# A change to a kernel

A Trainium2 kernel in raw Bass. Each change is traced through the code before it is run; then its result is given, and at the end why.

## The inputs

From the reference program:

~~~python
D_MODEL = 1024
BATCH = 1
SEQ = 512
DEPTH = 1
CHUNK = 64
CONV_DIM = D_MODEL // 2
CONV_WIDTH = 31
N_HEADS = 8
HEAD_DIM = 64
ATT_DIM = N_HEADS * HEAD_DIM
QBLOCK = 128
D_FF = ((8 * D_MODEL + 3 * 256 - 1) // (3 * 256)) * 256
EPS = 1e-6
IN_COLS = 2 * CONV_DIM + 3 * ATT_DIM + 2 * D_MODEL
MOBA_HEADS = D_MODEL // 128
MOBA_WIDTH = MOBA_HEADS * HEAD_DIM
DIFF_HEADS = D_MODEL // 256
DIFF_QK_WIDTH = DIFF_HEADS * 2 * HEAD_DIM
DIFF_VDIM = 2 * HEAD_DIM
DIFF_WIDTH = DIFF_HEADS * DIFF_VDIM
MIX_WIDTH = MOBA_WIDTH + DIFF_WIDTH
IN_WIDTH = 4 * MOBA_WIDTH + 2 * DIFF_QK_WIDTH + 2 * DIFF_WIDTH
MOBA_BLOCK = 256
MOBA_TOPK = 3
MOBA_QCHUNK = 32
DIFF_QBLOCK = 128
NORM_EPS = 1e-6
NEG_INF = -1e30
_drawn_inputs = setup_inputs
def setup_inputs(seed=0):
    out = dict(first_inputs(seed))
    for name, value in second_inputs(seed + 1).items():
        if name != "x":
            out[name + "_2"] = value
    return out
def setup_inputs(seed=0):
    import zlib
    import numpy as np
    out = dict(_drawn_inputs(seed))
    spreads = {}
    factors = {'conv_ln_b': 4.366,
     'b_conv_branch': 2.746,
     'norm_g_2': 7.524,
     'moba_q_norm_2': 8.0,
     'moba_k_norm_2': 8.0,
     'diff_q_norm_2': 8.0,
     'diff_k_norm_2': 8.0,
     'lambda_q1_2': 8.0,
     'lambda_k1_2': 6.279,
     'lambda_q2_2': 5.84,
     'lambda_k2_2': 8.0,
     'diff_subln_2': 8.0}
    for name, (base, spread) in spreads.items():
        noise = np.random.default_rng([zlib.crc32(name.encode()), seed]).standard_normal(out[name].shape)
        drawn = base * np.exp(spread * noise) if base else spread * noise
        out[name] = __import__('jax').numpy.asarray(drawn.astype(out[name].dtype))
    for name, factor in factors.items():
        out[name] = (out[name] * factor).astype(out[name].dtype)
    return out
~~~

## The kernel

This version passes the check below. Parts that the changes do not touch are left out, as marked.

~~~python
from contextlib import ExitStack
import numpy as np
import concourse.bass as bass
from concourse import mybir
F32 = mybir.dt.float32
F32R = mybir.dt.float32r
BF16 = mybir.dt.bfloat16
ALU = mybir.AluOpType
ACT = mybir.ActivationFunctionType
AX = mybir.AxisListType
P = 128
T = 512
D = 1024
KC = D // P
TB = T // P
CONV = 512
CC = CONV // P
TAPS = 31
FF = 2816
FC = FF // P
# ... lines 21 to 23 left out
UNIT = KC * P
U_GLU, U_V, U_QK, U_LO, U_STEP = 0, 8, 12, 20, 24
U_AT, U_WO, U_UP, U_DN = 40, 44, 52, 96
U_Q2, U_VG, U_W2, UNITS = 120, 136, 152, 160
DN_UNITS = 3
DN_CHUNKS = (8, 8, 6)
# ... lines 30 to 39 left out
class Steps:
    def __init__(self, eng, sem):
        self.eng, self.sem, self.base, self.k, self.i, self.per = eng, sem, 0, 0, None, 0
# ... lines 43 to 49 left out
    def enter(self, i, per, first=0):
        self.i, self.per = i, per
        self.base += self.k - first * per
        self.first, self.k = first, 0
# ... lines 54 to 57 left out
def two_layer_block(nc, xT, vecs, wstream, outT):
    with ExitStack() as ctx:
# ... lines 60 to 70 left out
        ones = place("ones", [P, P], F32)
        ident = place("ident", [P, P], F32)
# ... lines 73 to 80 left out
        a_hi = place("a_hi", [P, KC, T], F32R)
        a_lo = place("a_lo", [P, KC, T], F32R)
        b_hi = place("b_hi", [P, KC, T], F32R)
        b_lo = place("b_lo", [P, KC, T], F32R)
        w_raw = place("w_raw", [P, 4, UNIT], F32)
        w_hi = place("w_hi", [P, 2, UNIT], F32R)
# ... lines 87 to 135 left out
        sq_m = put("sq_m", [P, KC, T], F32)
# ... lines 137 to 141 left out
        wx_hi = put("wx_hi", [P, 2, UNIT], F32R)
        wx_lo = put("wx_lo", [P, 2, UNIT], F32R)
        put = arena_map(at["b_hi"])
        wy_hi = put("wy_hi", [P, 2, UNIT], F32R)
        wy_lo = put("wy_lo", [P, 2, UNIT], F32R)
# ... lines 147 to 153 left out
        sq_f = put("sq_f", [P, KC, T], F32)
        put = arena_map()
        sq_f2 = put("sq_f2", [P, KC, T], F32)
# ... lines 157 to 198 left out
        ps = ctx.enter_context(nc.psum_tensor("ps", [P, 8, 512], F32))
# ... lines 200 to 204 left out
        hi_ready, lo_ready, units_done = sem("hi_ready"), sem("lo_ready"), sem("units_done")
# ... lines 206 to 208 left out
        sq_ready, acc_ready, stat_ready, var_ready, std_ready = (
            sem("sq_ready"), sem("acc_ready"), sem("stat_ready"), sem("var_ready"), sem("std_ready"))
# ... lines 211 to 244 left out
        def chunk(buf, j):
            if isinstance(j, int):
                return buf[:, j, :]
            return buf[:, bass.ds(j, 1), :].rearrange("p a n -> p (a n)")
# ... lines 249 to 295 left out
        def _(sp_eng):
# ... lines 297 to 309 left out
            def load(n4):
                for k in range(4):
                    sp_eng.wait_ge(lo_ready, n4 * 4 + (k - 3))
                    sp_eng.dma_start(w_raw[:, k:k + 1, :],
                                     wstream[bass.ds(n4 * 4 + k, 1)].rearrange("a p n -> p a n")
                                     ).then_inc(raw_loaded[k], 16)
            with sp_eng.Fori(1, U_WO // 4 + 1) as n4:
                load(n4)
            sp_eng.wait_ge(m1_ready, KC)
            sp_eng.dma_start(resid[:, :, :], xT).then_inc(x_again, 16)
            with sp_eng.Fori(U_WO // 4 + 1, UNITS // 4) as n4:
                load(n4)
# ... lines 322 to 326 left out
        def _(pe):
            def products(out, s_hi, s_lo, m_hi, m_lo, first=False, last=False):
                pe.matmul(out, s_hi, m_hi, start=first, stop=False, skip_group_check=True)
                pe.matmul(out, s_hi, m_lo, start=False, stop=False, skip_group_check=True)
                return pe.matmul(out, s_lo, m_hi, start=False, stop=last, skip_group_check=True)
            def unit_tile(n, slot, bank, m_hi, m_lo, chunks=KC, at_chunk=0, first=True, last=True, fresh=None, late=None, middle=None):
                pe.wait_ge(lo_ready, n + 1)
                for c in range(chunks):
# ... lines 335 to 341 left out
                    mm = products(ps[:, bank, :], w_hi[:, slot, w], w_lo[:, slot, w],
                                  m_hi[:, at_chunk + c, :], m_lo[:, at_chunk + c, :],
                                  first=first and c == 0, last=last and c == chunks - 1)
                mm.then_inc(units_done, 1)
            def four_tiles(i, u0, t0, m_hi, m_lo, fresh=None, late=None):
                for k in range(4):
# ... lines 348 to 359 stand in the diff
            def first_four(u0, t0, m_hi, m_lo, x_hi, x_lo, fresh):
                def weights(k, c):
                    w = slice(c * P, (c + 1) * P)
                    return (w_hi[:, k, w], w_lo[:, k, w]) if k < 2 else (x_hi[:, k - 2, w], x_lo[:, k - 2, w])
                def piece(k, c):
                    mm = products(ps[:, FIRST_BANKS[k], :], *weights(k, c), m_hi[:, c, :], m_lo[:, c, :],
                                  first=c == 0, last=c == KC - 1)
                    if c == KC - 1:
                        mm.then_inc(units_done, 1)
                pe.wait_ge(tile_drained, CREDIT + t0)
                for c in range(KC):
# ... lines 371 to 377 stand in the diff
                        piece(k, c)
# ... lines 379 to 385 stand in the diff
                    pe.wait_ge(lo_ready, u0 + u + 1)
                    for kk in range(2):
                        c = 2 * u + kk
                        for b in range(TB):
                            tok = slice(b * P, (b + 1) * P)
                            w = slice(kk * 512, (kk + 1) * 512)
                            mm = products(ps[:, b, :], a_hi[:, c, tok], a_lo[:, c, tok],
                                          w_hi[:, u % 2, w], w_lo[:, u % 2, w], first=c == 0, last=c == KC - 1)
                    mm.then_inc(units_done, 1)
            pe.wait_ge(consts, CONSTS)
            for c in range(KC):
# ... lines 397 to 400 left out
                mm = products(ps[:, 0, :], w_hi[:, 0, w], w_lo[:, 0, w], a_hi[:, c, :], a_lo[:, c, :],
                              first=c == 0, last=c == KC - 1)
            mm.then_inc(units_done, 1)
            for k in range(1, 4):
                if k == 3:
                    spread(r_exp0, 0)
                unit_tile(k, k % 2, k, a_hi, a_lo, middle=(lambda: total(sq_x, 1)) if k == 2 else None)
            for n in range(4, 8):
                pe.wait_ge(tile_drained, CREDIT + (n - 3 if n < 6 else 1))
                unit_tile(n, n % 2, GLU_BANKS[n], a_hi, a_lo)
            pe.wait_ge(tile_drained, CREDIT + 6)
            token_tiles(U_V)
            def scores(h):
# ... lines 414 to 416 left out
                for j in (0, 1, 3, 2):
                    o = Z_COL[j]
                    key = slice(j * P, (j + 1) * P)
                    products(z[:, o:o + (TB - j) * P], k_hi[rows, key], k_lo[rows, key], q_hi[rows, j * P:T], q_lo[rows, j * P:T],
                             first=j != 3)
# ... lines 422 to 463 left out
            def half_tile(n, side, bank, m_hi, m_lo, at_chunk, chunks=range(CC)):
                for c in chunks:
                    w = slice((side * CC + c) * P, (side * CC + c + 1) * P)
                    mm = products(ps[:, bank, :], w_hi[:, n % 2, w], w_lo[:, n % 2, w], m_hi[:, at_chunk + c, :], m_lo[:, at_chunk + c, :],
                                  first=c == 0, last=c == CC - 1)
                return mm
            def conv_unit(i):
                n = gate_unit(12 + i) + 1
                pe.wait_ge(lo_ready, n + 1)
# ... lines 473 to 476 left out
                half_tile(n, 1, 0, c_hi, c_lo, 0).then_inc(units_done, 1)
# ... lines 478 to 483 left out
            def conv_square_sum():
                pe.wait_ge(att_drained, 1)
                for c in range(CC):
                    pe.wait_ge(sq_ready, KC + c + 1)
# ... lines 488 to 495 left out
            for g in range(4):
                pe.wait_ge(tile_drained, CREDIT + (T_QK + 6, T_QK + 7, T_QK + 8, T_G + 2)[g])
                unit_tile(U_LO + g, g % 2, LO_BANKS[g], a_hi, a_lo)
# ... lines 499 to 518 left out
            for u in range(4):
                n = U_AT + u
                pe.wait_ge(lo_ready, n + 1)
                if u == 0:
                    for side in range(2):
                        half_tile(n, side, AT_BANKS[side], b_hi, b_lo, CC, range(CC - 1))
                    pe.wait_ge(att_drained, HEADS)
                if u == 3:
                    pe.wait_ge(split_lo, KC + CC + 1)
                chunks = range(CC - 1, CC) if u == 0 else range(CC)
                half_tile(n, 0, AT_BANKS[2 * u], b_hi, b_lo, CC, chunks).then_inc(att_tiles, 1)
# ... lines 530 to 537 stand in the diff
            first_four(U_UP, T_UP, b_hi, b_lo, wx_hi, wx_lo, 2 * KC + CC)
            total(sq_m, 3)
            unit_tile(U_UP + 4, 0, 0, b_hi, b_lo)
            spread(r_exp2, 2)
            unit_tile(U_UP + 5, 1, 1, b_hi, b_lo)
            for k in (2, 3):
                pe.wait_ge(tile_drained, 4 + T_UP + k + 1)
                unit_tile(U_UP + 4 + k, k % 2, k, b_hi, b_lo)
            with pe.Fori(2, FC // 2) as i:
                four_tiles(i, U_UP, T_UP, b_hi, b_lo)
            pe.wait_ge(split_lo, 3 * KC + CC + 16)
            with pe.Fori(0, 2) as i:
                for k in range(4):
                    pe.wait_ge(tile_drained, i * 4 + (T_DN + k + 1))
                    for r in range(DN_UNITS):
                        if k == 0 and r == 2:
                            pe.wait_ge(split_lo, 3 * KC + CC + FC)
# ... lines 555 to 562 stand in the diff
            x2 = 3 * KC + CC + FC
            first_four(U_Q2, T_Q2, a_hi, a_lo, wy_hi, wy_lo, x2)
            total(sq_f2, 5)
            unit_tile(U_Q2 + 4, 0, 0, a_hi, a_lo)
            spread(r_exp3, 4)
            unit_tile(U_Q2 + 5, 1, 1, a_hi, a_lo)
            for k in (2, 3):
                pe.wait_ge(tile_drained, 4 + T_Q2 + k + 1)
                unit_tile(U_Q2 + 4 + k, k % 2, k, a_hi, a_lo)
            def query_half(u, half):
                n, bank = U_Q2 + u, 0 if u % 2 else 7
                if half == 0:
                    pe.wait_ge(tile_drained, CREDIT + T_Q2 + (u - 1 if u > 9 else 8))
                    pe.wait_ge(row_copied, 3)
                    pe.wait_ge(lo_ready, n + 1)
                for k in range(4 * half, 4 * half + 4):
                    w = slice(k * P, (k + 1) * P)
                    mm = products(ps[:, bank, :], w_hi[:, n % 2, w], w_lo[:, n % 2, w], a_hi[:, k, :], a_lo[:, k, :],
                                  first=k == 0, last=k == KC - 1)
                if half:
                    mm.then_inc(units_done, 1)
# ... lines 584 to 586 left out
            def square_sums(first, last):
                for u in range(first, last):
# ... lines 589 to 594 left out
                    pe.matmul(out, sel, sq_high(u), start=u % KC == 0, stop=False, skip_group_check=True)
                    mm = pe.matmul(out, sel, sq_lo[:, u % KC, :], start=False, stop=u % KC == KC - 1, skip_group_check=True)
# ... lines 597 to 609 left out
            def value_half(c, half):
# ... lines 611 to 613 left out
                if half == 0:
# ... lines 615 to 620 left out
                    pe.wait_ge(lo_ready, n + 1)
                for k in range(4 * half, 4 * half + 4):
                    w = slice(k * P, (k + 1) * P)
                    mm = products(ps[:, v_bank(c), :], w_hi[:, n % 2, w], w_lo[:, n % 2, w], a_hi[:, k, :], a_lo[:, k, :],
                                  first=k == 0, last=k == KC - 1)
                if half:
                    mm.then_inc(units_done, 1)
# ... lines 628 to 704 left out
            def gate_half(c, half):
# ... lines 706 to 708 left out
                if half == 0:
# ... lines 710 to 713 left out
                    pe.wait_ge(lo_ready, n + 1)
                for k in range(4 * half, 4 * half + 4):
                    w = slice(k * P, (k + 1) * P)
                    mm = products(ps[:, GATE_BANK, :], w_hi[:, n % 2, w], w_lo[:, n % 2, w], a_hi[:, k, :], a_lo[:, k, :],
                                  first=k == 0)
                if half:
                    mm.then_inc(units_done, 1)
# ... lines 721 to 730 left out
            def out_chunks(t, first, last):
                high, low = (wo_hi[t - 2], wo_lo[t - 2]) if t in (2, 3) else (w_hi[:, t % 2, :], w_lo[:, t % 2, :])
                if first == 0:
                    pe.wait_ge(lo_ready, U_W2 + t + 1)
                for n in range(first, last):
# ... lines 736 to 738 left out
                    mm = products(ps[:, W2_BANKS[t], :], high[:, w], low[:, w], b_hi[:, j, :], b_lo[:, j, :],
                                  first=n == 0, last=n == KC - 1)
                if last == KC:
                    mm.then_inc(units_done, 1)
# ... lines 743 to 826 left out
        def _(act):
            A = Steps(act, act_step)
            def split_weights(n4, k, width=UNIT):
                act.wait_ge(raw_loaded[k], (n4 + 1) * 16)
                if not (isinstance(n4, int) and n4 * 4 + k < 2):
                    act.wait_ge(units_done, n4 * 4 + (k - 1))
                act.activation(w_hi[:, k % 2, 0:width], w_raw[:, k, 0:width], ACT.Copy).then_inc(hi_ready, 1)
            def ahead(n4, k, width=UNIT):
                split_weights(n4 if k < 2 else n4 + 1, (k + 2) % 4, width)
# ... lines 836 to 838 left out
            def split_first(u, k, hi):
                act.wait_ge(raw_loaded[k], (u // 4 + 1) * 16)
                act.activation(hi, w_raw[:, k, :], ACT.Copy).then_inc(hi_ready, 1)
            def split_next(u, k):
                act.wait_ge(raw_loaded[k], (u // 4 + 2) * 16)
                act.wait_ge(units_done, u + k + 1)
                act.activation(w_hi[:, k, :], w_raw[:, k, :], ACT.Copy).then_inc(hi_ready, 1)
            def row(q, dst):
                act.wait_ge(row_ready, q + 1)
                act.activation(dst[:, :], ps[:, 7, :], ACT.Copy).then_inc(row_copied, 1)
            act.preload_act_table(ACT.Sqrt)
            act.wait_ge(gain_loaded, 16)
            for c in range(KC):
                act.wait_ge(x_loaded[c], 16)
                act.activation(a_hi[:, c, :], resid[:, c, :], ACT.Copy, scale=col("g_mix_pre", c)).then_inc(split_hi, 1)
                if c == 0:
                    act.wait_ge(half_loaded, 16)
                    act.activation(w_hi[:, 0, 0:UNIT // 2], w_raw[:, 0, 0:UNIT // 2], ACT.Copy).then_inc(half_hi, 1)
                if c == 2:
                    act.wait_ge(raw_loaded[0], 16)
                    act.activation(w_hi[:, 0, UNIT // 2:], w_raw[:, 0, UNIT // 2:], ACT.Copy).then_inc(half_hi, 1)
            split_weights(0, 1)
            for c in range(KC):
                act.activation(sq_x[:, c, :], resid[:, c, :], ACT.Square).then_inc(sq_ready, 1)
# ... lines 863 to 880 left out
            def split_unit(n):
                split_weights(n // 4, n % 4)
# ... lines 883 to 914 left out
            def head_out(h):
                rows = slice(64 * (h % 2), 64 * (h % 2) + 64)
                act.wait_ge(av_ready, h + 1)
                act.activation(b_hi[rows, CC + h // 2, :], ps[rows, 7, :], ACT.Copy).then_inc(att_hi_done, 1)
# ... lines 919 to 927 left out
            def conv_squares():
                act.wait_ge(stage_lo, 4)
                for c in range(CC):
                    act.wait_ge(conv_y, c + 1)
                    act.activation(LN_SQ[c], conv_acc[:, c, :], ACT.Square).then_inc(sq_ready, 1)
# ... lines 933 to 966 left out
            for h in range(1, HEADS):
# ... lines 968 to 1005 left out
                split_unit(U_STEP + 2 * h + 3)
# ... lines 1007 to 1013 left out
            for t in range(KC):
                if t % 2 == 0:
                    split_unit(U_AT + 2 + t // 2)
                act.wait_ge(x_new, t + 1)
                act.activation(a_hi[:, t, :], ps[:, AT_BANKS[t], :], ACT.Copy).then_inc(split_hi, 1)
# ... lines 1019 to 1038 stand in the diff
            row(2, scale_row)
            def up_pair(i, kk):
                act.wait_ge(tile_drained, i * 4 + (CREDIT + T_UP + 2 * kk + 1))
                act.activation(up_s[:, kk, :], up_g[:, kk, :], ACT.Silu).then_inc(sig_ready, 1)
                act.wait_ge(x_new, i * 2 + (2 * KC + kk + 1))
                act.activation(chunk(h_hi, i * 2 + kk), up_h[:, kk, :], ACT.Copy).then_inc(split_hi, 1)
            ahead(U_UP // 4 + 1, 0)
            up_pair(0, 0)
            ahead(U_UP // 4 + 1, 1)
            up_pair(0, 1)
            up_pair(1, 0)
            ahead(U_UP // 4 + 1, 2)
            ahead(U_UP // 4 + 1, 3)
            up_pair(1, 1)
            with act.Fori(2, FC // 2) as i:
                for kk in range(2):
                    ahead(i + U_UP // 4, 2 * kk)
# ... lines 1056 to 1070 stand in the diff
            row(4, scale_row)
            def square_q(u):
                act.wait_ge(tile_drained, CREDIT + T_Q2 + u + 1)
                if u >= KC:
                    act.wait_ge(ssq_ready, 1)
                y = y_qk[:, y_of(u), :]
                act.activation(sq_high(u), y, ACT.Square)
                act.activation(sq_q[:, u % KC, :], y, ACT.Square).then_inc(sq2_hi, 1)
            def split_out(t):
                n, k = U_W2 + t, t % 4
                act.wait_ge(raw_loaded[k], (n // 4 + 1) * 16)
                if t >= 4:
                    act.wait_ge(units_done, n - 3 if t < 6 else n - 1)
                dst = wo_hi[t - 2][:, :] if t < 4 else w_hi[:, k % 2, :]
                act.activation(dst, w_raw[:, k, :], ACT.Copy).then_inc(hi_ready, 1)
# ... lines 1086 to 1141 left out
            def square_out(c):
                act.wait_ge(raw_copied, c // 2 + 1)
                act.activation(d_sq[:, :], att2[:, 0, :], ACT.Square).then_inc(dsq_ready, 1)
# ... lines 1145 to 1149 left out
            def high_mixed(c):
# ... lines 1151 to 1154 left out
                act.activation(b_hi[:, chunk_of(c), :], att2[:, c % 2, :], ACT.Copy).then_inc(split_hi, 1)
# ... lines 1156 to 1245 left out
        def _(dve):
# ... lines 1247 to 1258 left out
            def newton(y, v, t):
# ... lines 1260 to 1263 left out
                V.do(ts(t, t, -0.5, ALU.mult, 1.5, ALU.add))
# ... lines 1265 to 1267 left out
            def norm(q, count, r_exp):
                var, t, r = (ps[:, 6, n * TB:(n + 1) * TB] for n in (1, 2, 3))
                y = ncol[:, 1, :]
                dve.wait_ge(stat_ready, q + 1)
                ts(var, ps[:, 6, 0:TB], 1.0 / count, ALU.mult, EPS, ALU.add).then_inc(var_ready, 1)
# ... lines 1273 to 1278 left out
                V.wait()
                V.do(dve.scalar_tensor_tensor(out=r, in0=t, scalar=1.5, in1=y, op0=ALU.add, op1=ALU.mult))
                V.wait()
                dve.tensor_copy(r_exp[:, :, :], r.rearrange("p (b o) -> p b o", o=1).to_broadcast([P, TB, P])
                                ).then_inc(rexp_ready, 1)
# ... lines 1284 to 1293 stand in the diff
                dve.wait_ge(half_hi, n + 1)
                low(w_lo[:, 0, w], w_raw[:, 0, w], w_hi[:, 0, w]).then_inc(half_lo, 1)
            for c in range(KC):
                dve.wait_ge(split_hi, c + 1)
                low_scaled(a_lo[:, c, :], resid[:, c, :], col("g_mix_pre", c), a_hi[:, c, :]).then_inc(split_lo, 1)
                if c in (0, 2):
                    half_low(c // 2)
            for c in range(1, KC):
                add_square(sq_x, 0, c)
            norm(0, D, r_exp0)
            dve.wait_ge(row_copied, 1)
            def drain(dst, t, u, bank):
                dve.wait_ge(units_done, u + 1)
                tt(dst, ps[:, bank, :], scale_row[:, :], ALU.mult).then_inc(tile_drained, 1)
            dve.wait_ge(consts, CONSTS)
            dve.wait_ge(vec_loaded, 16)
            def some_taps(first, last):
                for n in range(first, last):
# ... lines 1312 to 1314 left out
                    acc = conv_acc[:, c, :]
                    if k == 0:
                        V.wait()
                        V.do(ts(part, src, w, ALU.mult, col("conv_b", c), ALU.add))
                    elif k == 1:
                        V.do(ts(part, src, w, ALU.mult))
                    else:
                        V.wait(back=1)
                        V.do(dve.scalar_tensor_tensor(out=acc if k == TAPS - 1 else part, in0=src, scalar=w, in1=part,
                                                      op0=ALU.mult, op1=ALU.add))
# ... lines 1325 to 1327 left out
            def glu_drain(n):
                dst = glu_b if n % 2 else glu_a
                drain(dst[:, n // 2 % 2, :], n, n, GLU_BANKS[n])
# ... lines 1331 to 1333 left out
            def qk_drain(n):
                dst = k_raw if n % 2 else q_raw
                drain(dst[:, n // 2, :], None, U_QK + n, QK_BANKS[n % 2])
            def gate_drain(g):
                dst = g_lo8[:, g, :] if g < KC else g_hi8[:, g - KC, :]
                drain(dst, None, gate_unit(g), LO_BANKS[g] if g < 4 else 0)
# ... lines 1340 to 1347 left out
            def softplus(h):
# ... lines 1349 to 1351 left out
                dve.scalar_tensor_tensor(out=sp[:, :], in0=z_of(h), scalar=0.0, in1=soft[:, :],
                                         op0=ALU.max, op1=ALU.add).then_inc(sp_ready, 1)
# ... lines 1354 to 1356 left out
            def head_low(h):
                rows = slice(64 * (h % 2), 64 * (h % 2) + 64)
                dve.wait_ge(att_hi_done, h + 1)
                low(b_lo[rows, CC + h // 2, :], ps[rows, 7, :], b_hi[rows, CC + h // 2, :]).then_inc(att_drained, 1)
            def centre():
                dve.wait_ge(mean_ready, 1)
                for c in range(CC):
                    dve.scalar_tensor_tensor(out=conv_acc[:, c, :], in0=ps[:, 0, :], scalar=-1.0 / CONV, in1=conv_acc[:, c, :],
                                             op0=ALU.mult, op1=ALU.add).then_inc(conv_y, 1)
            def conv_variance():
                dve.wait_ge(mean_ready, 2)
                ts(ln_v, ps[:, 7, :], 1.0 / CONV, ALU.mult, EPS, ALU.add).then_inc(ln_var, 1)
# ... lines 1369 to 1379 left out
            def conv_silu(c):
                dve.wait_ge(conv_sig, c + 1)
                dve.scalar_tensor_tensor(out=conv_acc[:, c, :], in0=conv_acc[:, c, :], scalar=col("ln_b", c), in1=CONV_E[c],
                                         op0=ALU.add, op1=ALU.mult).then_inc(conv_act, 1)
# ... lines 1384 to 1386 left out
            def lambda_sums():
# ... lines 1388 to 1390 left out
                dve.tensor_reduce(small[:, 0:2], lam_prod[:, :, :], AX.X, ALU.add).then_inc(lam_sum, 1)
            def conv_drain(t):
                if t % 2 == 0:
                    dve.wait_ge(conv_tiles, t // 2 + 1)
                else:
                    dve.wait_ge(units_done, gate_unit(12 + t // 2) + 2)
                dve.wait_ge(sig_ready, CC + t + 1)
                dve.scalar_tensor_tensor(out=m1_of(t), in0=ps[:, 0 if t % 2 else 7, :], scalar=col("b_branch", t), in1=g_lo8[:, t, :],
                                         op0=ALU.add, op1=ALU.mult).then_inc(m1_ready, 1)
# ... lines 1400 to 1410 left out
            for b in range(TB):
                dve.wait_ge(units_done, U_V + 4)
# ... lines 1413 to 1469 left out
            def att_merge(t):
# ... lines 1471 to 1473 left out
                else:
                    dve.wait_ge(units_done, U_AT + t // 2 + 1)
# ... lines 1476 to 1478 left out
                tt(x, x, m1_of(t), ALU.add).then_inc(x_new, 1)
            def att_low(t):
                dve.wait_ge(split_hi, KC + CC + t + 1)
                low(a_lo[:, t, :], ps[:, AT_BANKS[t], :], a_hi[:, t, :]).then_inc(split_lo, 1)
            for t in range(KC):
                att_merge(t)
                if t:
                    att_low(t - 1)
            att_low(KC - 1)
# ... lines 1488 to 1495 stand in the diff
                dve.wait_ge(row_ready, q + 1)
                dve.wait_ge(tile_drained, CREDIT + (T_UP if q == 1 else T_Q2))
                def lows(c):
                    dve.wait_ge(split_hi, n_hi + c + 1)
                    low_scaled(dst_lo[:, c, :], resid[:, c, :], col(gain_next, c), dst_hi[:, c, :]).then_inc(split_lo, 1)
                for c in range(KC):
                    V.do(tt(src[:, c, :], src[:, c, :], ps[:, 7, :], ALU.mult))
                    V.wait()
                    dve.scalar_tensor_tensor(out=resid[:, c, :], in0=src[:, c, :], scalar=col(gain_post, c),
                                             in1=resid[:, c, :], op0=ALU.mult, op1=ALU.add).then_inc(x_new, 1)
                    if c:
                        lows(c - 1)
                lows(KC - 1)
                for c in range(1, KC):
                    add_square(sq, n_sq, c)
                norm(q + 1, D, r_exp)
                dve.wait_ge(row_copied, (q + 1) // 2 + 1)
            copy_tiles(mix, sq_m, KC + CC)
            dve.wait_ge(x_again, 16)
            new_residual(1, mix, sq_m, 2 * KC + CC, "g_mix_post", "g_ffn_pre", b_hi, b_lo, 2 * KC + CC, r_exp2)
            def up_pairs(i, banks):
                for kk in range(2):
                    j = i * 2 + kk
                    drain(up_g[:, kk, :], None, i * 4 + (U_UP + 2 * kk), banks[2 * kk])
                    drain(up_u[:, kk, :], None, i * 4 + (U_UP + 2 * kk + 1), banks[2 * kk + 1])
# ... lines 1521 to 1524 left out
                    low(chunk(h_lo, j), up_h[:, kk, :], chunk(h_hi, j)).then_inc(split_lo, 1)
            up_pairs(0, FIRST_BANKS)
            with dve.Fori(1, FC // 2) as i:
# ... lines 1528 to 1537 left out
            for k in range(4):
                drain(y_qk[:, y_of(k), :], None, U_Q2 + k, FIRST_BANKS[k])
            def query_drain(u):
                bank = u % 4 if u < KC else 0 if u % 2 else 7
                drain(y_qk[:, y_of(u), :], None, U_Q2 + u, bank)
            def row_variance(n):
                dve.wait_ge(ssq_ready, n + 1)
                ts(ps[0:32, ROWS_V[n], :], ps[0:32, ROWS_U[n], :], 1.0 / 64, ALU.mult, EPS, ALU.add).then_inc(rows_var, 1)
# ... lines 1546 to 1564 left out
            def value_drain(c):
                if c >= KC:
                    return
                dve.wait_ge(units_done, v_unit(c) + 1)
# ... lines 1569 to 1649 left out
            def gate2_drain(c):
                if c >= KC:
                    return
                dve.wait_ge(units_done, g_unit(c) + 1)
# ... lines 1654 to 1675 left out
            def root(c):
# ... lines 1677 to 1684 left out
                dve.scalar_tensor_tensor(out=att2[:, 0, :], in0=d_sq[:, :], scalar=1.5, in1=d_y[:, :],
                                         op0=ALU.add, op1=ALU.mult).then_inc(d_final, 1)
# ... lines 1687 to 1747 left out
            for t in range(KC):
                dve.wait_ge(units_done, U_W2 + t + 1)
                tt(out_sb[:, t, :], ps[:, W2_BANKS[t], :], resid[:, t, :], ALU.add).then_inc(out_ready, 1)
        @block.gpsimd
        def _(pool):
            def low_weights(n4, k, width=UNIT):
                pool.wait_ge(hi_ready, n4 * 4 + (k + 1))
                pool.tensor_tensor(w_lo[:, k % 2, 0:width], w_raw[:, k, 0:width], w_hi[:, k % 2, 0:width].bitcast(F32),
                                   ALU.subtract).then_inc(lo_ready, 1)
            def ahead(n4, k, width=UNIT):
                low_weights(n4 if k < 2 else n4 + 1, (k + 2) % 4, width)
            pool.memset(ones[:, :], 1.0).then_inc(consts, 1)
            pool.memset(ident[:, :], 0.0).then_inc(consts, 1)
# ... lines 1761 to 1786 left out
            pool.sem_inc(lo_ready, 1)
# ... lines 1788 to 1791 left out
            def low_unit(n):
                low_weights(n // 4, n % 4)
# ... lines 1794 to 1799 left out
            def conv_clamp(c):
                pool.wait_ge(conv_y, CC + c + 1)
                pool.tensor_scalar(CONV_E[c], conv_acc[:, c, :], col("ln_b", c), -80.0, ALU.add, ALU.max).then_inc(conv_clamped, 1)
            for n in (18, 19, 20):
                low_unit(n)
            soft_low(0)
            for n in (21, 22, 23):
                low_unit(n)
            clamp(0)
            low_unit(24)
            clamp(1)
            low_unit(25)
            clamp(2)
            low_unit(26)
            clamp(3)
            low_unit(27)
            soft_low(1)
            for h in range(1, HEADS):
# ... lines 1818 to 1823 left out
                low_unit(U_STEP + 2 * h + 2)
                if h == 2:
                    conv_clamp(2)
                    conv_clamp(3)
                if h + 1 < HEADS:
                    soft_low(h + 1)
                low_unit(U_STEP + 2 * h + 3)
# ... lines 1831 to 1843 stand in the diff
            for r in range(4):
                ahead(U_DN // 4, r, DN_CHUNKS[(r + 2) % 3] * P)
            pool.memset(sel_f[:, :, :], 0.0).then_inc(pool_step, 1)
            ahead(U_DN // 4 + 1, 0, DN_CHUNKS[0] * P)
            pool.wait_ge(pool_step, 1)
            pool.affine_select(out=sel_f[:, :, :].rearrange("p j (h f) -> p j h f", h=2),
                               in_=sel_f[:, :, :].rearrange("p j (h f) -> p j h f", h=2),
                               compare_op=ALU.not_equal, fill=1.0, base=0, pattern=[[-2, 16], [-1, 2], [0, 64]],
                               channel_multiplier=1).then_inc(pool_step, 1)
# ... lines 1853 to 1864 stand in the diff
            pool.memset(rows_lo[:, :].bitcast(F32), 0.0).then_inc(rows_zeroed, 1)
            pool.wait_ge(dist_ready, 1)
            pool.affine_select(out=dist[:, :], in_=dist[:, :], compare_op=ALU.is_ge, fill=NEG, base=T - P,
                               pattern=[[-1, T]], channel_multiplier=1).then_inc(dist_ready, 1)
            def square_low(u):
# ... lines 1870 to 1873 left out
            def hold():
                held.wait()
                held.do(pool.tensor_tensor(small[:, 28:29], small[:, 26:27], small[:, 27:28], ALU.add))
            def low_of(out, in0, high):
                return pool.tensor_tensor(out, in0, high.bitcast(F32), ALU.subtract)
            def stage_qk(c):
# ... lines 1880 to 1882 left out
                for n, (dst, src, hi) in enumerate(((q2_lo, j, q2_hi), (k2_lo, KC + j, k2_hi))):
                    pool.wait_ge(qk2_hi, 2 * c + n + 1)
                    hold()
                    low_of(dst[:, :], y_qk[:, src, :], hi[:, :]).then_inc(qk2_lo, 1)
# ... lines 1887 to 1898 left out
            def mixed_low(c):
                j = chunk_of(c)
                pool.wait_ge(split_hi, 4 * KC + CC + FC + c + 1)
                hold()
                low_of(b_lo[:, j, :], att2[:, c % 2, :], b_hi[:, j, :]).then_inc(mixed_ready, 1)
            held.do(pool.memset(small[:, 26:28], 0.0))
            def low_out(t):
                n, k = U_W2 + t, t % 4
                hi, lo = (wo_hi[t - 2][:, :], wo_lo[t - 2][:, :]) if t in (2, 3) else (w_hi[:, k % 2, :], w_lo[:, k % 2, :])
                pool.wait_ge(hi_ready, n + 1)
                pool.tensor_tensor(lo, w_raw[:, k, :], hi.bitcast(F32), ALU.subtract).then_inc(lo_ready, 1)
# ... lines 1910 to 1949 left out
            for c in range(0, KC - 2, 2):
# ... lines 1951 to 1960 left out
                if c + 5 < KC:
                    low_unit(v_unit(c + 5))
                gate_clamp(c + 3)
                mixed_low(c + 1)
                if c + 4 < KC - 1:
                    low_unit(g_unit(c + 4))
# ... lines 1967 to 1977 left out
def _stream(w_in, w_conv_branch, w_att_branch, w_out, w_up, w_down, w_in_2, w_out_2):
# ... lines 1979 to 1988 left out
    g = list(t[20:36])
    tc, ta = tiles(w_conv_branch), tiles(w_att_branch)
    cb = [np.concatenate([tc[2 * i], tc[2 * i + 1]], axis=1) for i in range(4)]
    ab = [np.concatenate([ta[2 * i], ta[2 * i + 1]], axis=1) for i in range(4)]
# ... lines 1993 to 2006 stand in the diff
    w2 = list(tiles(w_out_2))
    units = glu + v + qk + g + ab + wo + up + dn + q2 + vg2 + w2
    assert len(units) == UNITS
    return np.ascontiguousarray(np.stack(units))
# ... lines 2011 to 2036 left out
~~~

## The check

Each version is built for the chip and then run in the instruction-level simulator with its race detector on. The run must end, and the outputs must be finite and agree with the reference within bounds. A version can fail by a data race, a semaphore race, a deadlock, NaN or inf, wrong values, a read of memory that it has not written, or a refusal by the build. The simulator fills memory that was never written with NaN and refuses most reads of bytes that still belong to an earlier tile.

## Change 1, to the kernel above

~~~diff
--- before.py
+++ after.py
@@ -348,12 +348,15 @@
                     pe.wait_ge(tile_drained, i * 4 + (t0 + k + 1))
                     unit_tile(i * 4 + (u0 + k), k % 2, k, m_hi, m_lo, fresh=fresh if k == 0 else None,
                               late=late if k == 0 else None)
+            def total_part(sq, c, first, last):
+                for b in range(TB):
+                    mm = pe.matmul(ps[:, 6, b:b + 1], sq[:, c, b * P:(b + 1) * P], ones[:, 0:1],
+                                   start=first and b == 0, stop=last, skip_group_check=True)
+                if last:
+                    mm.then_inc(stat_ready, 1)
             def total(acc, n):
                 pe.wait_ge(acc_ready, n)
-                for b in range(TB):
-                    mm = pe.matmul(ps[:, 6, b:b + 1], acc[:, 0, b * P:(b + 1) * P], ones[:, 0:1],
-                                   start=b == 0, stop=True, skip_group_check=True)
-                mm.then_inc(stat_ready, 1)
+                total_part(acc, 0, True, True)
             def extra(count, src):
                 for _ in range(count):
                     pe.matmul(ps[:, 5, :], tri[:, :], src, start=True, stop=True, skip_group_check=True)
@@ -371,7 +374,7 @@
                     pe.wait_ge(split_lo, fresh + c + 1)
                     for k in range(4 if c < 5 else 2):
                         if c == 0:
-                            pe.wait_ge(lo_ready, u0 + k + 1)
+                            pe.wait_ge(lo_ready, u0 + (k + 2) % 4 + 1)
                         piece(k, c)
                 for k in (2, 3):
                     for c in range(5, KC):
@@ -379,7 +382,7 @@
             def spread(r_exp, q):
                 pe.wait_ge(rexp_ready, q + 1)
                 for b in range(TB):
-                    mm = pe.matmul(ps[:, 7, b * P:(b + 1) * P], r_exp[:, b, :], ident[:, :], start=True, stop=True)
+                    mm = pe.transpose(ps[:, 7, b * P:(b + 1) * P], r_exp[:, b, :], ident[:, :])
                 mm.then_inc(row_ready, 1)
             def token_tiles(u0):
                 for u in range(4):
@@ -530,8 +533,11 @@
                 half_tile(n, 1, AT_BANKS[2 * u + 1], b_hi, b_lo, CC, chunks).then_inc(units_done, 1)
             with pe.Fori(0, 2) as i:
                 four_tiles(i, U_WO, T_WO, a_hi, a_lo, fresh=KC + CC)
+            pe.wait_ge(acc_ready, 2)
+            total_part(sq_m, 0, True, False)
             extra(4, a_hi[:, 0, :])
-            total(sq_m, 2)
+            pe.wait_ge(sq_ready, 2 * KC + CC)
+            total_part(sq_m, KC - 1, False, True)
             extra(6, a_hi[:, 0, :])
             spread(r_exp2, 1)
             extra(15, a_hi[:, 0, :])
@@ -555,8 +561,11 @@
                         m = DN_UNITS * k + r
                         unit_tile(i * 12 + (U_DN + m), m % 2, k, h_hi, h_lo, chunks=DN_CHUNKS[r],
                                   at_chunk=8 * r, first=r == 0, last=r == DN_UNITS - 1)
+            pe.wait_ge(acc_ready, 4)
+            total_part(sq_f, 0, True, False)
             extra(4, h_hi[:, 12, :])
-            total(sq_f, 4)
+            pe.wait_ge(sq_ready, 4 * KC + CC)
+            total_part(sq_f, KC - 1, False, True)
             extra(6, h_hi[:, 12, :])
             spread(r_exp3, 3)
             extra(15, h_hi[:, 12, :])
@@ -1019,20 +1028,23 @@
                 if t + 2 < KC:
                     high_gate(t + 2)
             act.preload_act_table(ACT.Sqrt)
-            with act.Fori(0, 2) as i:
-                for k in range(4):
-                    act.wait_ge(units_done, i * 4 + (U_WO + k + 1))
-                    act.activation(chunk(sq_m, i * 4 + k), ps[:, k, :], ACT.Square).then_inc(sq_ready, 1)
-                    ahead(i + U_WO // 4, k)
-            def new_residual(q, n_new, dst, gain, sq, later):
+            for j in range(KC):
+                act.wait_ge(units_done, U_WO + j + 1)
+                act.activation(sq_m[:, j, :], ps[:, j % 4, :], ACT.Square).then_inc(sq_ready, 1)
+                if j < 6:
+                    split_unit(U_WO + j + 2)
+                if j == 5:
+                    split_first(U_UP, 0, wx_hi[:, 0, :])
+                    split_first(U_UP, 1, wx_hi[:, 1, :])
+                if j >= 6:
+                    split_unit(U_UP + j - 4)
+            def new_residual(q, n_new, dst, gain, sq):
                 std(q)
-                for u, k, hi in later:
-                    split_first(u, k, hi)
                 for c in range(KC):
                     act.wait_ge(x_new, n_new + c + 1)
                     act.activation(dst[:, c, :], resid[:, c, :], ACT.Copy, scale=col(gain, c)).then_inc(split_hi, 1)
                     act.activation(sq[:, c, :], resid[:, c, :], ACT.Square).then_inc(sq_ready, 1)
-            new_residual(1, KC, b_hi, "g_ffn_pre", sq_m, ((U_UP, 2, wx_hi[:, 0, :]), (U_UP, 3, wx_hi[:, 1, :])))
+            new_residual(1, KC, b_hi, "g_ffn_pre", sq_m)
             split_next(U_UP, 0)
             split_next(U_UP, 1)
             std(2)
@@ -1056,15 +1068,20 @@
                     ahead(i + U_UP // 4, 2 * kk + 1)
                     up_pair(i, kk)
             act.preload_act_table(ACT.Sqrt)
-            with act.Fori(0, 2) as i:
-                for k in range(4):
-                    for r in range(DN_UNITS):
-                        m = DN_UNITS * k + r
-                        if r == 2:
-                            act.wait_ge(units_done, i * 12 + (U_DN + m + 1))
-                            act.activation(chunk(sq_f, i * 4 + k), ps[:, k, :], ACT.Square).then_inc(sq_ready, 1)
-                        ahead(i * 3 + (U_DN // 4 + m // 4), m % 4, DN_CHUNKS[(r + 2) % 3] * P)
-            new_residual(3, 2 * KC + FC, a_hi, "g_2", sq_f2, ((U_Q2, 2, wy_hi[:, 0, :]), (U_Q2, 3, wy_hi[:, 1, :])))
+            for j in range(KC):
+                for r in range(DN_UNITS):
+                    m = DN_UNITS * j + r
+                    if r == 2:
+                        act.wait_ge(units_done, U_DN + m + 1)
+                        act.activation(sq_f[:, j, :], ps[:, j % 4, :], ACT.Square).then_inc(sq_ready, 1)
+                    if m < 22:
+                        ahead(U_DN // 4 + m // 4, m % 4, DN_CHUNKS[(r + 2) % 3] * P)
+                    if m == 21:
+                        split_first(U_Q2, 0, wy_hi[:, 0, :])
+                        split_first(U_Q2, 1, wy_hi[:, 1, :])
+                    if m >= 22:
+                        split_unit(U_Q2 + m - 20)
+            new_residual(3, 2 * KC + FC, a_hi, "g_2", sq_f2)
             split_next(U_Q2, 0)
             split_next(U_Q2, 1)
             std(4)
@@ -1284,10 +1301,10 @@
                 if q in (0, 4):
                     dve.tensor_copy(ncol[:, 2, :], r)
             dve.sem_inc(tile_drained, CREDIT)
-            def add_square(sq, n_sq, c):
+            def add_square(sq, n_sq, c, last=KC - 1):
                 dve.wait_ge(sq_ready, n_sq + c + 1)
                 V.wait()
-                add = V.do if c < KC - 1 else (lambda x: x.then_inc(acc_ready, 1))
+                add = V.do if c < last else (lambda x: x.then_inc(acc_ready, 1))
                 add(tt(sq[:, 0, :], sq[:, 0, :], sq[:, c, :], ALU.add))
             def half_low(n):
                 w = slice(n * UNIT // 2, (n + 1) * UNIT // 2)
@@ -1488,8 +1505,8 @@
             def copy_tiles(dst, sq, n_sq):
                 for j in range(KC):
                     dve.wait_ge(sq_ready, n_sq + j + 1)
-                    if j:
-                        add_square(sq, n_sq, j)
+                    if 0 < j < KC - 1:
+                        add_square(sq, n_sq, j, last=KC - 2)
                     dve.tensor_copy(dst[:, j, :], ps[:, j % 4, :]).then_inc(tile_drained, 1)
             def new_residual(q, src, sq, n_sq, gain_post, gain_next, dst_hi, dst_lo, n_hi, r_exp):
                 norm(q, D, r_exp)
@@ -1831,13 +1848,12 @@
             def low_first(u, k, hi, lo):
                 pool.wait_ge(hi_ready, u + k + 1)
                 pool.tensor_tensor(lo, w_raw[:, k, :], hi.bitcast(F32), ALU.subtract).then_inc(lo_ready, 1)
-            with pool.Fori(U_AT // 4, U_UP // 4) as n4:
-                for k in range(4):
-                    ahead(n4, k)
-            for k in (2, 3):
-                low_first(U_UP, k, wx_hi[:, k - 2, :], wx_lo[:, k - 2, :])
-            for k in (2, 3):
-                ahead(U_UP // 4, k)
+            for n in range(U_AT + 2, U_UP):
+                low_unit(n)
+            for k in (0, 1):
+                low_first(U_UP, k, wx_hi[:, k, :], wx_lo[:, k, :])
+            for n in range(U_UP + 2, U_UP + 6):
+                low_unit(n)
             with pool.Fori(U_UP // 4 + 1, U_DN // 4) as n4:
                 for k in range(4):
                     ahead(n4, k)
@@ -1853,12 +1869,12 @@
             ahead(U_DN // 4 + 1, 1, DN_CHUNKS[1] * P)
             pool.wait_ge(pool_step, 2)
             pool.tensor_copy(sel_t[:, :, :], sel_f[:, :, :]).then_inc(sel_ready, 1)
-            for m in range(6, 6 * 4):
+            for m in range(6, 22):
                 ahead(U_DN // 4 + m // 4, m % 4, DN_CHUNKS[(m + 2) % 3] * P)
-            for k in (2, 3):
-                low_first(U_Q2, k, wy_hi[:, k - 2, :], wy_lo[:, k - 2, :])
-            for k in (2, 3):
-                ahead(U_Q2 // 4, k)
+            for k in (0, 1):
+                low_first(U_Q2, k, wy_hi[:, k, :], wy_lo[:, k, :])
+            for n in range(U_Q2 + 2, U_Q2 + 6):
+                low_unit(n)
             pool.iota(dist[:, :], pattern=[[1, T]], base=P - T, channel_multiplier=-1,
                       allow_small_or_imprecise_dtypes=True).then_inc(dist_ready, 1)
             pool.memset(rows_hi[:, :].bitcast(F32), 0.0).then_inc(rows_zeroed, 1)
@@ -1993,14 +2009,14 @@
     g = g[:12] + [x for i in range(4) for x in (g[12 + i], cb[i])]
     wo = list(tiles(w_out))
     tu = tiles(w_up)
-    up = [tu[x] for j in range(FC) for x in (j, FC + j)]
+    up = [tu[x] for j in (1, 0, *range(2, FC)) for x in (j, FC + j)]
     dn = []
     for x in tiles(w_down):
         padded = np.zeros((P, DN_UNITS * UNIT), x.dtype)
         padded[:, :FC * P] = x
         dn += [padded[:, n * UNIT:(n + 1) * UNIT] for n in range(DN_UNITS)]
     t2 = tiles(w_in_2)
-    q2 = [t2[x] for base in (16, 20, 0, 4) for x in range(base, base + 4)]
+    q2 = [t2[x] for x in (18, 19, 16, 17, *range(20, 24), *range(8))]
     v2 = [t2[x] for i in range(4) for x in (24 + i, 8 + i)]
     g2 = [t2[x] for i in range(4) for x in (28 + i, 12 + i)]
     vg2 = v2[0:2] + g2[0:1] + [x for i in range(2, KC) for x in (v2[i], g2[i - 1])] + g2[7:8]
~~~

### Trace

1. Hunks in diff order.
 - PE `total`: split out as `total_part`, writing bank 6 columns 0..3 and incrementing `stat_ready` only when `last`.
 - `first_four`: the `lo_ready` wait becomes `u0 + (k + 2) % 4 + 1`.
 - `spread`: `pe.matmul` against `ident` becomes `pe.transpose`, bank 7.
 - PE after the output projection and after the down projection: chunk 0 is summed at `acc_ready` 2 or 4, chunk KC-1 at `sq_ready` 2*KC+CC or 4*KC+CC.
 - ACT: both square loops are unrolled. `split_first` now takes raw slots 0 and 1 into `wx_hi` and `wy_hi`. Units U_UP+2, +3 and U_Q2+2, +3 go through `split_unit`. `later` disappears.
 - DVE `add_square` and `copy_tiles`: the running sum stops at chunk 6.
 - Pool: low parts follow the new order.
 - `_stream`: the first pairs of `up` and `q2` are swapped.

2. Does `total_part` accumulate properly? The first call has start only at b=0, which clears the written bits of bank 6; columns 1..3 then find clear bits and overwrite. The second call has start False on every column, so each adds to the first. This is the accumulation rule on the Trainium skill's PSUM page. In between, `extra` writes bank 5 only, so nothing clears bank 6. The sum equals chunks 0..6 (folded into `sq[:, 0, :]`) plus chunk 7. For the plain `total` path, `total_part(acc, 0, True, True)` is the old body.

3. Does `acc_ready` still count? In `copy_tiles`, j runs 1..6 with `last=KC - 2`, so c=6 gives the increment. One per norm remains, matching the PE waits of 2 and 4. Chunk 7 is read after `sq_ready` 2*KC+CC = 20, which is ACT's eighth square. The count is sound.

4. Is `transpose` the same value? `r_exp[:, b, :]` transposed puts token values on the free axis, as the identity product did. The four results take disjoint columns of bank 7 and nothing accumulates. The declaration of `r_exp` is left out; `ident` and `ps` are F32, and the PSUM page has transposes write the input dtype uncast. No fault shows in the printed lines.

5. Do weights match tiles in `first_four`? New stream: units 52, 53 hold up pair 1, units 54, 55 hold pair 0. `weights(k, c)` takes k=0,1 from `w_hi` slots 0,1 and k=2,3 from `x_hi`. If 52, 53 go to `wx` and 54, 55 to `w_hi`, pieces 0,1 compute pair 0 and pieces 2,3 pair 1, the old bank meanings. The waits become 55, 56, 53, 54 for k=0..3, each the `lo_ready` count of the right unit. For Q2, tiles 16, 17 fall on units 122, 123 and 18, 19 on 120, 121. Consistent.

6. What does the ACT loop wait for? U_WO=44, U_UP=52. `split_unit(n)` calls `split_weights(n // 4, n % 4)`, which has
 `act.wait_ge(units_done, n4 * 4 + (k - 1))`, that is, n-1.
 - j=0: waits `units_done` 45, squares bank 0, then `split_unit(46)` needs 45. Met.
 - j=3: waits 48, `split_unit(49)` needs 48. Met.
 - j=5: waits 50, `split_unit(51)` needs 50. Met; then `split_first(U_UP, 0, …)` and `split_first(U_UP, 1, …)` wait only on `raw_loaded`.
 - j=6: waits 51, squares unit 50's bank, then `split_unit(U_UP + 6 - 4)` = `split_unit(54)`, n4=13, k=2, needs `units_done` 53.

7. Can `units_done` reach 53 there? Printed increments are one per unit: the drains wait u+1 for unit u, and the squares wait U_WO+j+1. After all eight output projection tiles (units 44..51) the count is 52. The 53rd increment must come from `first_four(U_UP, …)`, through `mm.then_inc(units_done, 1)` at c=KC-1. The n-1 formula assumes that unit n-2 = 52 used the slot before; here 52 went to `wx_hi`, and the slot's last reader was unit 50.

8. What does `first_four` need before that increment? It is later in PE order than `pe.wait_ge(sq_ready, 2 * KC + CC)`, the eighth square. ACT issues that square at j=7, after the blocked wait of j=6. The dependency closes:
 - ACT waits for `units_done` 53.
 - PE, having done `total_part(sq_m, 0, True, False)` at `acc_ready` 2 and `extra(4, …)`, waits for `sq_ready` 20, while it stands at 19.
 - A second loop lies behind it: `first_four` itself waits `lo_ready` 55 for k=0, the low part of unit 54, whose high part ACT has not written; it also waits `split_lo`, fed by `new_residual` on ACT.

9. Could another increment supply the missing count? The counts of each stage are 8 GLU, 4 V, 8 QK, 4 gate, 16 step, 4 AT (`units_done` only on side 1, `att_tiles` on side 0) and 8 WO, which is 52, with the unit boundaries of the constants. An extra increment would make the drains' waits of u+1 pass early. No printed line adds one, and the old `split_first` on k=2,3 had no `units_done` wait, so the old code never asked for 53 here.

10. Does the same shape recur? At m=22, `split_unit(122)` needs `units_done` 121, while the down projection ends at 120 and the eighth square still lies ahead at r=2. The same circle, not reached.

11. Remaining places. `raw_loaded[2]` for unit 54 is `load(13)` after `lo_ready` 51, which Pool reaches. Pool order 46..51, 52, 53, 54.. matches the `hi_ready` order. `split_next(U_UP, 0)` waits 53 after piece 0, whose reader is slot 0: fine. `wx_hi` is written earlier than before, during the last WO tiles; the arena lines that place it are left out, so overlap with a live buffer cannot be settled.

12. Weighing: the arithmetic of sums, streams and `lo_ready` is coherent, and an arena race on `wx_hi` is only possible through unseen lines. The wait for `units_done` 53 at j=6 is certain on every schedule and is met before any output. The forecast is that the run stops with ACT at that wait and PE at `sq_ready`.

Verdict before the run: it deadlocks (chance of passing: 4 in 100).

### Result

The version deadlocked.

~~~text
DeadlockException: Deadlock detected!
simulate(): machine quiescent with 47 timeline(s) still parked — deadlock:
  core 0 I-2041: parked on SemWait { wait: SyncWait { sync_type: semaphore, id: 128, ant_name: Some("sq_ready"), wait_mode: sem_ge_imm, wait_value: Some(20), wait_reg: None }, receive_overhead_ns: 29 }
  core 0 I-5151: parked on SemWait { wait: SyncWait { sync_type: semaphore, id: 120, ant_name: Some("units_done"), wait_mode: sem_ge_imm, wait_value: Some(53), wait_reg: None }, receive_overhead_ns: 8 }
~~~

## Trying a fix

Step 8's circle: I-5151 is ACT at `units_done` 53 in `split_unit(54)`, I-2041 is PE at `sq_ready` 20. Slots need only units 50 and 51 finished, counts 51 and 52. Step 10's twin needs 119 and 120; the m=22 wait must be explicit.

~~~diff
--- before.py
+++ after.py
@@ -1038,5 +1038,5 @@
                     split_first(U_UP, 1, wx_hi[:, 1, :])
                 if j >= 6:
-                    split_unit(U_UP + j - 4)
+                    split_first(U_UP, j - 4, w_hi[:, j - 6, :])
             def new_residual(q, n_new, dst, gain, sq):
                 std(q)
@@ -1081,5 +1081,6 @@
                         split_first(U_Q2, 1, wy_hi[:, 1, :])
                     if m >= 22:
-                        split_unit(U_Q2 + m - 20)
+                        act.wait_ge(units_done, U_DN + m + 1)
+                        split_first(U_Q2, m - 20, w_hi[:, m - 22, :])
             new_residual(3, 2 * KC + FC, a_hi, "g_2", sq_f2)
             split_next(U_Q2, 0)
~~~

At j=6 and j=7 the square's own wait already covers the slot's last reader, and `split_first` adds only the raw load. At m=22 and m=23 counts 119 and 120 come before PE needs the eighth square. `hi_ready` order and raw slots stay as Pool expects. Remaining risks are the earlier `wx_hi` write over an arena region whose lines are left out, and the transpose, which the deadlock hid. Chance of passing: 85 in 100.

The patched version passed the check.

The check passed, which confirms that neither circle remains and that the values agree within the bounds; the patched version was not run on a chip. The patch cures the fault: ACT no longer waits there for an increment from `first_four`, and each write of a `w_hi` slot still follows that slot's last reader. It gives up no part of the change. The second hunk was not tested alone. The forecast's doubt about `wx_hi` rested on left-out arena lines; the race detector found nothing there.

## Why change 1 failed

The printed waits and the message decide it: a wait must not need an increment that itself depends, directly or through other engines, on an instruction behind the wait in its own queue. Here ACT's wait for `units_done` 53 needs PE's `first_four`, and PE stands before it at `sq_ready` 20, which only ACT's square at j=7 gives. The `n - 1` threshold of `split_weights` fits only strict slot alternation. Before the change the same threshold asked for 51 and 52 at this point, because units 52 and 53 went to `w_hi`, and units 54 and 55 went to `wx_hi` with no `units_done` wait. The cycle is in the program, so a chip would hang; the Trainium skill's page on debugging hangs lists unsatisfiable waits as a cause.

The trace in hindsight. Steps 6 to 8 decided it, and they hold. Step 10's second circle is real by arithmetic, but the run stopped before it, so no run showed it. The patched version waits there for `U_DN + m + 1`, which is 119 and 120 and matches the last readers of the two slots. Step 4 and the arena doubt in step 11 rested on left-out lines; the pass shows no fault there in the simulator, which settles nothing about the chip.

To carry over. When a change sends some units of an alternating-slot stream to other buffers, recompute the slot-free threshold from the slot's actual last reader, and check that the increment it needs does not depend on an instruction later in the same queue.
